# A change to a kernel

A Trainium2 kernel in Tile for eight cores. Each change is traced through the code before it is run; then its result is given, and at the end why.

## The inputs

From the reference program:

~~~python
D_MODEL = 1024
BATCH = 1
SEQ = 1024
DEPTH = 1
DEC_BATCH = 1
DEC_SEQ = 2048
PAST_LEN = 128
D_MIX = 2 * D_MODEL
D_FOURIER = D_MIX // 4
N_FGROUPS = 8
F_GROUP = D_FOURIER // N_FGROUPS
D_SSM = D_MIX - D_FOURIER
HEAD_DIM = 64
N_HEADS = D_SSM // HEAD_DIM
N_BC_GROUPS = 4
HEADS_PER_GROUP = N_HEADS // N_BC_GROUPS
D_STATE = 128
D_CONV = 5
CONV_PAD = D_CONV // 2
CONV_DIM = D_SSM + 2 * N_BC_GROUPS * D_STATE
CHUNK = 128
D_PLE = 256
D_IN_PROJ = 2 * D_FOURIER + D_SSM + CONV_DIM + 2 * N_HEADS
EPS = 1e-6
kernel_name = 'hybrid_fnet_ssd_bidir_encoder'
_drawn_inputs = setup_float32
def setup_float32(seed: int = 0) -> dict:
    key = jax.random.key(0)
    ks = jax.random.split(key, 20)
    nrm = jax.random.normal
    return {
        'x_prompt': nrm(ks[0], (BATCH, SEQ, D_MODEL), jnp.float32),
        'x_sample': nrm(ks[1], (DEC_BATCH, DEC_SEQ, D_MODEL), jnp.float32),
        'p_prompt': nrm(ks[2], (DEPTH, BATCH, SEQ, D_PLE), jnp.float32),
        'p_sample': nrm(ks[3], (DEPTH, DEC_BATCH, DEC_SEQ, D_PLE), jnp.float32),
        'norm_w': 1.0 + 0.02 * nrm(ks[4], (DEPTH, D_MODEL), jnp.float32),
        'w_in': nrm(ks[5], (DEPTH, D_MODEL, D_IN_PROJ), jnp.float32) * D_MODEL ** -0.5,
        'w_fmix': nrm(ks[6], (DEPTH, N_FGROUPS, F_GROUP, F_GROUP), jnp.float32) * F_GROUP ** -0.5,
        'conv_w': nrm(ks[7], (DEPTH, D_CONV, CONV_DIM), jnp.float32) * D_CONV ** -0.5,
        'conv_b': 0.02 * nrm(ks[8], (DEPTH, CONV_DIM), jnp.float32),
        'a_log_f': jnp.log(jax.random.uniform(ks[9], (DEPTH, N_HEADS), jnp.float32, 1.0, 16.0)),
        'a_log_b': jnp.log(jax.random.uniform(ks[10], (DEPTH, N_HEADS), jnp.float32, 1.0, 16.0)),
        'dt_bias_f': _dt_bias(ks[11]),
        'dt_bias_b': _dt_bias(ks[12]),
        'd_skip': 1.0 + 0.1 * nrm(ks[13], (DEPTH, N_HEADS), jnp.float32),
        'ssd_norm_w': 1.0 + 0.02 * nrm(ks[14], (DEPTH, D_SSM), jnp.float32),
        'w_out': nrm(ks[15], (DEPTH, D_MIX, D_MODEL), jnp.float32) * D_MIX ** -0.5,
        'w_ple_in': nrm(ks[16], (DEPTH, D_PLE, D_MODEL), jnp.float32) * D_PLE ** -0.5,
        'w_ple_gate': nrm(ks[17], (DEPTH, D_MODEL, D_MODEL), jnp.float32) * D_MODEL ** -0.5,
        'final_norm_w': 1.0 + 0.02 * nrm(ks[18], (D_MODEL,), jnp.float32),
    }
def setup_float32(seed=0):
    import zlib
    import numpy as np
    out = dict(_drawn_inputs(seed))
    spreads = {}
    factors = {'norm_w': 3.143,
     'conv_b': 9.105,
     'ssd_norm_w': 16.015,
     'final_norm_w': 8.399,
     'd_skip': 8.0}
    for name, (base, spread) in spreads.items():
        noise = np.random.default_rng([zlib.crc32(name.encode()), seed]).standard_normal(out[name].shape)
        drawn = base * np.exp(spread * noise) if base else spread * noise
        out[name] = __import__('jax').numpy.asarray(drawn.astype(out[name].dtype))
    for name, factor in factors.items():
        out[name] = (out[name] * factor).astype(out[name].dtype)
    return out
def setup_inputs():
    return {k: jnp.asarray(v).astype(jnp.bfloat16) for k, v in setup_float32(0).items()}
~~~

## The kernel

This version passes the check below.

~~~python
import numpy as np
import ml_dtypes
import concourse.bass as bass
import concourse.tile as tile
from concourse import mybir
BF = mybir.dt.bfloat16
F32 = mybir.dt.float32
ACTF = mybir.ActivationFunctionType
ALU = mybir.AluOpType
PSUM = bass.MemoryType.PSUM
EPS = 1e-6
ALLC = [list(range(8))]
def input_shard_spec():
    return {}
def _consts(nc):
    bf = ml_dtypes.bfloat16
    j = np.arange(128)[:, None]
    l = np.arange(128)[None, :]
    m = np.stack([(j <= l), (j >= l), (j > l), (j < l), (j == l), np.ones((128, 128))], 1)
    masks = nc.inline_tensor(m.astype(bf), name="c_masks")
    c = np.arange(4)[:, None, None]
    mm = np.arange(512)[None, :, None]
    k = np.arange(512)[None, None, :]
    th = 2 * np.pi * (((c + 4 * mm) * k) % 2048) / 2048.0
    t = np.stack([np.cos(th), np.sin(th)], 1)
    t = t.reshape(4, 2, 4, 128, 512).transpose(3, 0, 2, 1, 4)
    dft = nc.inline_tensor(np.ascontiguousarray(t).astype(bf), name="c_dft")
    tp = np.ascontiguousarray(t[:, :, 0:2, :, 0:512:2])
    dftp = nc.inline_tensor(tp.astype(bf), name="c_dftp")
    a = np.arange(64)
    ph = 2 * np.pi * ((a[:, None] * a[None, :]) % 64) / 64.0
    ch = np.concatenate([np.cos(ph), -np.sin(ph)], 1) / 8.0
    chan = nc.inline_tensor(ch.astype(np.float32).astype(bf), name="c_chan")
    return masks, dft, dftp, chan
def kernel(tc, ins, outs):
    nc = tc.nc
    V, S, G, T = nc.vector, nc.scalar, nc.gpsimd, nc.tensor
    seqs = [("x_prompt", "p_prompt", 1024, 0), ("x_sample", "p_sample", 2048, 1)]
    c_masks, c_dft, c_dftp, c_chan = _consts(nc)
    pid = nc.partition_id()
    grp = pid // 2
    from contextlib import ExitStack
    es = ExitStack()
    with es:
        const = es.enter_context(tc.sbuf_pool(name="const", bufs=1))
        ov = es.enter_context(tc.sbuf_pool(name="ov", bufs=1))
        work = es.enter_context(tc.sbuf_pool(name="work", bufs=2))
        psA = es.enter_context(tc.psum_pool(name="psA", bufs=2))
        psB = es.enter_context(tc.psum_pool(name="psB", bufs=2))
        psC = es.enter_context(tc.psum_pool(name="psC", bufs=2))
        psD = es.enter_context(tc.psum_pool(name="psD", bufs=2))
        KB = 1024
        W = ov.tile([128, 8, 774], BF, name="W", offset=56 * KB)
        win = ins["w_in"]
        xTs = {}
        def load_xT(o, b):
            xT = ov.tile([128, 8, 512], BF, name="xT", bufs=2, offset=69 * KB)
            nc.sync.dma_start_transpose(out=xT[:], in_=o.x[0, b * 512:(b + 1) * 512, :])
            xTs[o.q, b] = xT
        xtoks = {}
        def load_xtok(o, b, eng=None):
            for i in range(4):
                xt = xtoks[o.q, b, i] = const.tile([128, 1024], BF, name="xtok", bufs=4)
                (eng or nc.sync).dma_start(out=xt[:], in_=o.x[0, b * 512 + i * 128:b * 512 + (i + 1) * 128, :])
        def wseg(eng, o, n, src):
            eng.dma_start(out=W[:, :, o:o + n],
                          in_=win[0, :, bass.ds(src, n)].rearrange("(k p) n -> p k n", p=128))
        class Q:
            pass
        qs = []
        for q, (xn, pn, N, si) in enumerate(seqs):
            o = Q()
            o.x, o.p, o.N, o.nch, o.nb, o.q = ins[xn], ins[pn], N, N // 128, N // 512, q
            qs.append(o)
        P, M = qs
        normw = const.tile([128, 8], BF, name="normw")
        normwf = const.tile([128, 8], F32, name="normwf")
        masks = const.tile([128, 6, 128], BF, name="masks")
        U, LO, SUF, PRE, ID, ONE = [masks[:, i, :] for i in range(6)]
        nh = const.tile([128, 4], F32, name="nh")
        def wscale(lo, hi):
            for k in range(8):
                V.tensor_scalar(W[:, k, lo:hi], W[:, k, lo:hi], normwf[:, k:k + 1], None, ALU.mult)
        def load_start():
            load_xT(M, 0)
            nc.scalar.dma_start(out=normw[:], in_=ins["norm_w"][0, :].rearrange("(k p) -> p k", p=128),
                                allow_slow_non_contiguous=True)
            wseg(nc.scalar, 0, 128, 2560 + 192 * pid)
            load_xtok(M, 0, nc.scalar)
            nc.scalar.dma_start(out=masks[:], in_=c_masks[:])
            wseg(nc.sync, 128, 64, 2560 + 128 + 192 * pid)
            wseg(nc.sync, 192, 64, 512 + 64 * pid)
            wseg(nc.sync, 256, 128, 4096 + 128 * grp)
            wseg(nc.sync, 384, 128, 4608 + 128 * grp)
            wseg(nc.sync, 512, 192, 1024 + 192 * pid)
            wseg(nc.sync, 704, 64, 64 * pid)
            wseg(nc.sync, 768, 3, 5120 + 3 * pid)
            wseg(nc.sync, 771, 3, 5144 + 3 * pid)
            V.tensor_copy(normwf[:], normw[:])
            G.memset(nh[:], -0.5)
            setup_loads()
            wscale(0, 128)
            wscale(128, 256)
        dtb = Aneg = dsk = cwT = cbr = diag = Gm = None
        cwr = hv = wf = chan = None
        def setup_loads():
            nonlocal cwr, cbr, hv, wf, chan
            cwr = const.tile([5, 448], BF, name="cwr")
            cw = ins["conv_w"]
            cb = ins["conv_b"]
            csegs = [(0, 192, 192 * pid), (192, 128, 1536 + 128 * grp), (320, 128, 2048 + 128 * grp)]
            cbr = const.tile([1, 448], BF, name="cbr")
            for o, n, src in csegs:
                G.dma_start(out=cwr[:, o:o + n], in_=cw[0, :, bass.ds(src, n)])
                G.dma_start(out=cbr[:, o:o + n], in_=cb[0:1, bass.ds(src, n)])
            hv = const.tile([128, 15], BF, name="hv")
            for i, nm in enumerate(["dt_bias_f", "dt_bias_b", "a_log_f", "a_log_b", "d_skip"]):
                G.dma_start(out=hv[:, 3 * i:3 * i + 3],
                            in_=ins[nm][0:1, bass.ds(3 * pid, 3)].partition_broadcast(128))
            wf = const.tile([64, 64], BF, name="wf")
            G.dma_start(out=wf[:], in_=ins["w_fmix"][0, bass.ds(pid, 1), :, :].rearrange("o c d -> (o c) d"))
            chan = const.tile([64, 128], BF, name="chan")
            G.dma_start(out=chan[:], in_=c_chan[:])
        def setup1():
            nonlocal dtb, Aneg, dsk
            dtb = const.tile([128, 6], F32, name="dtb")
            V.tensor_copy(dtb[:], hv[:, 0:6])
            Aneg = const.tile([128, 6], F32, name="Aneg")
            S.activation(Aneg[:], hv[:, 6:12], ACTF.Exp)
            V.tensor_scalar(Aneg[:], Aneg[:], -1.0, None, ALU.mult)
            dsf = const.tile([128, 3], F32, name="dsf")
            V.tensor_copy(dsf[:], hv[:, 12:15])
            dsk = const.tile([128, 3, 128], BF, name="dsk")
            for h in range(3):
                V.tensor_scalar(dsk[:, h, :], ID, dsf[:, h:h + 1], None, ALU.mult)
        def setup2():
            nonlocal cwT, diag
            cwT = const.tile([128, 4, 6], F32, name="cwT")
            diag = const.tile([128, 4, 5, 128], BF, name="diag")
            for i, (o, n) in enumerate([(0, 128), (128, 64), (192, 128), (320, 128)]):
                pt = psB.tile([128, 2, 8], BF, tag="b", name="pt_cw")
                T.transpose(pt[0:n, 0, 0:5], cwr[:, o:o + n], masks[0:5, 4, 0:5])
                T.transpose(pt[0:n, 1, 0:1], cbr[:, o:o + n], masks[0:1, 4, 0:1])
                V.tensor_copy(cwT[0:n, i, 0:5], pt[0:n, 0, 0:5])
                V.tensor_copy(cwT[0:n, i, 5:6], pt[0:n, 1, 0:1])
                for k in range(5):
                    V.tensor_scalar(diag[0:n, i, k, 0:n], masks[0:n, 4, 0:n], cwT[0:n, i, k:k + 1], None, ALU.mult)
        buildG = None
        def setup3():
            nonlocal Gm, buildG
            pg = psB.tile([128, 128], F32, tag="b", name="pg")
            T.matmul(pg[64:128, 0:64], chan[:, 0:64], wf[:], start=True, stop=True)
            T.matmul(pg[64:128, 64:128], chan[:, 64:128], wf[:], start=True, stop=True)
            pgs = work.tile([128, 128], F32, name="ri")
            S.copy(pgs[64:128, :], pg[64:128, :])
            Gm = const.tile([128, 2, 4, 256], BF, name="Gm")
            lay = [[(0, 1), (0, 1), (1, 1), (1, 1)], [(0, 1), (1, 1), (1, 1), (0, -1)],
                   [(0, 1), (0, -1), (1, 1), (1, -1)], [(0, 1), (1, -1), (1, 1), (0, 1)]]
            def build():
                for q, N in enumerate((1024, 2048)):
                    for c in range(4):
                        for i, (w, sg) in enumerate(lay[c]):
                            G.tensor_scalar(Gm[64:128, q, c, 64 * i:64 * i + 64], pgs[64:128, 64 * w:64 * w + 64],
                                            float(sg) / float(np.sqrt(N)), None, ALU.mult)
                            yield 1
            buildG = build()
        dft = ov.tile([128, 4, 4, 2, 512], BF, name="dft", offset=0)
        dftp = const.tile([128, 4, 2, 2, 256], BF, name="dftp")
        wple = const.tile([128, 2, 1024], BF, name="wple")
        ssw = const.tile([128, 16], BF, name="ssw")
        fnw = const.tile([128, 1024], BF, name="fnw")
        L = {}
        def load_dft():
            for c in range(4):
                nc.sync.dma_start(out=dft[:, c], in_=c_dft[:, c])
            nc.sync.dma_start(out=dftp[:], in_=c_dftp[:])
        def load_small():
            G.memset(ssw[:], 1.0)
            snv = ins["ssd_norm_w"][0, :].rearrange("(r f) -> f r", f=192)
            sswv = ssw[:].rearrange("p (r two) -> p r two", two=2)
            nc.sync.dma_start(out=sswv[:, :, 0], in_=snv[0:128, :], allow_slow_non_contiguous=True)
            nc.sync.dma_start(out=sswv[0:64, :, 1], in_=snv[128:192, :], allow_slow_non_contiguous=True)
            nc.sync.dma_start(out=wple[:], in_=ins["w_ple_in"][0].rearrange("(k p) n -> p k n", p=128))
            nc.sync.dma_start(out=fnw[:], in_=ins["final_norm_w"][:].unsqueeze(0).partition_broadcast(128))
        def load_wout():
            wout = L["wout"] = ov.tile([128, 16, 1024], BF, name="wout", offset=0)
            wo = ins["w_out"]
            for r in range(8):
                b = 512 + 192 * r
                nc.sync.dma_start(out=wout[:, 2 * r, :], in_=wo[0, b:b + 128, :])
                nc.sync.dma_start(out=wout[0:64, 2 * r + 1, :], in_=wo[0, b + 128:b + 192, :])
                nc.sync.dma_start(out=wout[64:128, 2 * r + 1, :], in_=wo[0, 64 * r:64 * r + 64, :])
        def load_wgate():
            wgate = L["wgate"] = ov.tile([128, 8, 1024], BF, name="wgate", offset=32 * KB)
            nc.sync.dma_start(out=wgate[:], in_=ins["w_ple_gate"][0].rearrange("(k p) n -> p k n", p=128))
        for o in qs:
            q, N = o.q, o.N
            off = 32 * KB
            def big(shape, dt, name, nbytes):
                nonlocal off
                if q == 0:
                    return const.tile(shape, dt, name=name)
                t = ov.tile(shape, dt, name=name, offset=off)
                off += nbytes
                return t
            o.C = big([128, N], BF, f"C{q}", 2 * N)
            o.u = big([128, N + 4], BF, f"u{q}", 2 * N + 64)
            o.sz = big([128, o.nch, 256], BF, f"sz{q}", 512 * o.nch)
            o.Sb = big([128, o.nch, 192], BF, f"Sb{q}", 384 * o.nch)
            V.memset(o.u[:, 0:2], 0.0)
            V.memset(o.u[:, N + 2:N + 4], 0.0)
            o.dt = const.tile([128, o.nch, 6], F32, name=f"dt{q}")
            o.a = const.tile([128, o.nch, 6], BF, name=f"a{q}")
            o.ey = const.tile([128, o.nch, 6], F32, name=f"ey{q}")
            o.dec = const.tile([128, o.nch, 6], F32, name=f"dec{q}")
            o.hf = const.tile([128, 192], F32, name=f"hf{q}")
            o.hb = const.tile([128, 192], F32, name=f"hb{q}")
            o.ysend = const.tile([128, o.nch, 258], BF, name=f"ys{q}")
            o.B, o.xs, o.pr, o.rs, o.R = {}, {}, {}, {}, {}
        def sq1(o, b, i):
            if i == 0:
                o.rs[b] = work.tile([128, 4], F32, name="ss", bufs=3)
            xt = xtoks.pop((o.q, b, i))
            S.activation(xt[:], xt[:], ACTF.Square, accum_out=o.rs[b][:, i:i + 1])
        def rfin_a(o, b):
            ss = o.rs[b]
            rstd = work.tile([128, 4], F32, name="rstd", bufs=4)
            V.tensor_scalar(rstd[:], ss[:], 1.0 / 1024, EPS, ALU.mult, ALU.add)
            G.tensor_tensor(rstd[:], rstd[:], nh[:, 0:4], ALU.pow)
            rb = work.tile([128, 4, 128], BF, name="rb", bufs=1)
            for i in range(4):
                V.tensor_scalar(rb[:, i, :], ONE, rstd[:, i:i + 1], None, ALU.mult)
            o.rs[b] = (rstd, rb)
        def rfin_b(o, b):
            rstd, rb = o.rs[b]
            rp = psC.tile([128, 512], F32, tag="c", name="rp")
            for i in range(4):
                T.matmul(rp[:, i * 128:(i + 1) * 128], rb[:, i, :], ID, start=True, stop=True)
            rrow = const.tile([128, 512], F32, name="rrow", bufs=2)
            S.copy(rrow[:], rp[:])
            o.rs[b] = (rstd, rrow)
        def stats(o, b):
            for i in range(4):
                sq1(o, b, i)
            rfin_a(o, b)
            rfin_b(o, b)
        pend = []
        def flush():
            for dst, src in pend:
                S.copy(dst, src)
            pend.clear()
        def in_proj(o, b, early=None):
            xT = xTs[o.q, b]
            pr = o.pr[b] = const.tile([128, 3, 516], BF, name="projr", bufs=3)
            if b == 0:
                V.memset(pr[:, :, 0:2], 0.0)
            else:
                G.tensor_copy(pr[:, :, 0:2], o.pr[b - 1][:, :, 512:514])
            if b == o.nb - 1:
                V.memset(pr[:, :, 514:516], 0.0)
            pps = {}
            def mm(t):
                pp = pps[t] = psA.tile([128, 512], F32, tag="a", name="pp")
                for k in range(8):
                    T.matmul(pp[:], W[:, k, t * 128:(t + 1) * 128], xT[:, k, :], start=(k == 0), stop=(k == 7))
            def evac(t):
                dst = o.u[:, 2 + b * 512:2 + (b + 1) * 512] if t == 1 else pr[:, max(0, t - 1), 2:514]
                V.tensor_tensor(dst, pps[t][:], o.rs[b][1][:], ALU.mult)
            for t in range(4):
                if not (early and t < 2):
                    mm(t)
                elif t == 0:
                    mm(0)
                    mm(1)
                    early()
                evac(t)
                if t == 3 and b > 0:
                    G.tensor_copy(o.pr[b - 1][:, :, 514:516], pr[:, :, 2:4])
                yield 1
            rstd = o.rs[b][0]
            for i in range(4):
                c = b * 4 + i
                pp = psA.tile([128, 262], F32, tag="a", name="ppt")
                for k in range(8):
                    T.matmul(pp[:], xT[:, k, i * 128:(i + 1) * 128], W[:, k, 512:774], start=(k == 0), stop=(k == 7))
                S.activation(o.sz[:, c, :], pp[:, 0:256], ACTF.Silu, scale=rstd[:, i:i + 1])
                flush()
                V.scalar_tensor_tensor(o.dt[:, c, :], pp[:, 256:262], rstd[:, i:i + 1], dtb[:], ALU.mult, ALU.add)
                yield 1
        def softp(o, b):
            cs = slice(b * 4, b * 4 + 4)
            S.activation(o.dt[:, cs, :], o.dt[:, cs, :], ACTF.Softplus)
            V.tensor_tensor(o.a[:, cs, :], o.dt[:, cs, :],
                            Aneg[:].unsqueeze(1).to_broadcast([128, 4, 6]), ALU.mult)
        def conv(o, b):
            pr = o.pr[b]
            for t in range(2):
                pc = psB.tile([128, 512], F32, tag="b", name="pc")
                for k in range(5):
                    T.matmul(pc[:], diag[:, 2 + t, k, :], pr[:, 1 + t, k:k + 512],
                             start=(k == 0), stop=(k == 4))
                if t == 0:
                    o.B[b] = work.tile([128, 512], BF, name="Bc")
                    dst = o.B[b][:]
                else:
                    dst = o.C[:, b * 512:(b + 1) * 512]
                S.activation(dst, pc[:], ACTF.Silu, bias=cwT[:, 2 + t, 5:6])
                yield 1
            o.xs[b] = work.tile([128, 4, 192], BF, name="xs")
            for i in range(4):
                c = b * 4 + i
                pc = psB.tile([128, 192], F32, tag="b", name="pcx")
                T.matmul(pc[:], masks[0:1, 5, :], cbr[:, 0:192], start=True, stop=False, skip_group_check=True)
                for k in range(5):
                    T.matmul(pc[:, 0:128], pr[:, 0, i * 128 + k:i * 128 + k + 128], diag[:, 0, k, :],
                             start=False, stop=(k == 4), skip_group_check=True)
                for k in range(5):
                    T.matmul(pc[:, 128:192], o.u[0:64, c * 128 + k:c * 128 + k + 128], diag[0:64, 1, k, 0:64],
                             start=False, stop=(k == 4), skip_group_check=True)
                S.activation(o.xs[b][:, i, :], pc[:], ACTF.Silu)
                yield 1
        def mkR(o, c):
            R = o.R[c] = work.tile([128, 2, 3, 128], BF, name="R", bufs=3)
            for d, m in enumerate((U, LO)):
                G.tensor_tensor(R[:, d], m.unsqueeze(1).to_broadcast([128, 3, 128]),
                                o.a[:, c, 3 * d:3 * d + 3].unsqueeze(2).to_broadcast([128, 3, 128]), ALU.mult)
        def intra(o, b, nxt=None, fill=None, ahead=False):
            cs = slice(b * 4, b * 4 + 4)
            pd = psC.tile([128, 3, 4, 6], F32, tag="c", name="pd")
            for d, (m_in, m_ex) in enumerate([(U, SUF), (LO, PRE)]):
                hs = slice(3 * d, 3 * d + 3)
                T.matmul(pd[:, 0, :, hs], m_in, o.a[:, cs, hs], start=True, stop=True, skip_group_check=True)
                T.matmul(pd[:, 1, :, hs], m_ex, o.a[:, cs, hs], start=True, stop=True, skip_group_check=True)
            T.matmul(pd[:, 2], ONE, o.a[:, cs, :], start=True, stop=True, skip_group_check=True)
            S.activation(o.ey[:, cs, :], pd[:, 0], ACTF.Exp)
            S.activation(o.dec[:, cs, :], pd[:, 2], ACTF.Exp)
            wgt = work.tile([128, 4, 2, 6], BF, name="wgt")
            S.activation(wgt[:, :, 1, :], pd[:, 1], ACTF.Exp)
            V.tensor_tensor(wgt[:, :, 1, :], wgt[:, :, 1, :], o.dt[:, cs, :], ALU.mult)
            V.tensor_copy(wgt[:, :, 0, :], o.dt[:, cs, :])
            pb = psB.tile([128, 4, 128], BF, tag="b", name="pb")
            for i in range(4):
                c = b * 4 + i
                T.transpose(pb[:, i, :], o.B[b][:, i * 128:(i + 1) * 128], ID)
            Bt = work.tile([128, 4, 128], BF, name="Bt")
            S.copy(Bt[:], pb[:])
            pcb = psA.tile([128, 4, 128], F32, tag="a", name="pcb")
            for i in range(4):
                c = b * 4 + i
                T.matmul(pcb[:, i, :], o.B[b][:, i * 128:(i + 1) * 128], o.C[:, c * 128:(c + 1) * 128],
                         start=True, stop=True)
            cbm = work.tile([128, 4, 2, 128], BF, name="cbm")
            V.tensor_tensor(cbm[:], pcb[:].unsqueeze(2).to_broadcast([128, 4, 2, 128]),
                            masks[:, 0:2, :].unsqueeze(1).to_broadcast([128, 4, 2, 128]), ALU.mult)
            Es = {}
            def expo(i):
                c = b * 4 + i
                R = o.R.pop(c)
                pse = psC.tile([128, 3, 128], F32, tag="c", name="pse")
                T.matmul(pse[:], SUF, R[:, 0], start=True, stop=False)
                T.matmul(pse[:], PRE, R[:, 1], start=False, stop=True)
                E = Es[i] = work.tile([128, 3, 128], BF, name="E", bufs=3)
                S.activation(E[:], pse[:], ACTF.Exp)
            def chunk_a(i):
                c = b * 4 + i
                E = Es[i]
                GG = work.tile([128, 2, 3, 128], BF, name="GG")
                V.tensor_tensor(GG[:], E[:].unsqueeze(1).to_broadcast([128, 2, 3, 128]),
                                cbm[:, i].unsqueeze(2).to_broadcast([128, 2, 3, 128]), ALU.mult)
                XX = work.tile([128, 2, 6, 64], BF, name="XX")
                xsv = o.xs[b][:, i, :].rearrange("p (h d) -> p h d", h=3)
                for v, eng in ((1, G), (0, V)):
                    eng.tensor_tensor(XX[:, v].rearrange("p (d h) e -> p d h e", d=2),
                                      xsv.unsqueeze(1).to_broadcast([128, 2, 3, 64]),
                                      wgt[:, i, v].rearrange("p (d h) -> p d h", d=2).unsqueeze(3).to_broadcast([128, 2, 3, 64]),
                                      ALU.mult)
                return GG, XX
            def chunk_b(i, GG, XX):
                c = b * 4 + i
                pS = psD.tile([128, 384], F32, tag="d", name="pS")
                T.matmul(pS[:], Bt[:, i, :], XX[:, 1].rearrange("p h d -> p (h d)"), start=True, stop=True)
                pend.append((o.Sb[:, c, :], pS[:, 192:384]))
                if c > 0:
                    po = psC.tile([128, 3, 64], F32, tag="c", name="pof")
                    T.matmul(po[:].rearrange("p h d -> p (h d)"), o.C[:, c * 128:(c + 1) * 128], o.Hf[:], start=True, stop=True)
                py = psD.tile([128, 192], F32, tag="d", name="py")
                for h in range(3):
                    T.matmul(py[:, 64 * h:64 * h + 64], dsk[:, h, :], o.xs[b][:, i, 64 * h:64 * h + 64],
                             start=True, stop=False, skip_group_check=True)
                    for d in range(2):
                        T.matmul(py[:, 64 * h:64 * h + 64], GG[:, d, h, :], XX[:, 0, 3 * d + h, :],
                                 start=False, stop=(d == 1), skip_group_check=True)
                yd = o.ysend[:, c, 0:192]
                if c == 0:
                    V.memset(o.hf[:], 0.0)
                    S.copy(yd, py[:])
                else:
                    t = work.tile([128, 3, 64], BF, name="tf")
                    V.tensor_tensor(t[:], po[:], o.ey[:, c, 0:3].unsqueeze(2).to_broadcast([128, 3, 64]), ALU.mult)
                    V.tensor_tensor(yd, py[:], t[:].rearrange("p h d -> p (h d)"), ALU.add)
                if c < o.nch - 1:
                    for h in range(3):
                        hs = slice(64 * h, 64 * h + 64)
                        V.scalar_tensor_tensor(o.hf[:, hs], o.hf[:, hs], o.dec[:, c, h:h + 1], pS[:, hs],
                                               ALU.mult, ALU.add)
                    o.Hf = work.tile([128, 192], BF, name="Hf")
                    V.tensor_copy(o.Hf[:], o.hf[:])
            expo(0)
            for i in range(4):
                t3 = chunk_a(i)
                if i < 2:
                    mkR(o, b * 4 + i + 2)
                if ahead and i < 3:
                    expo(i + 1)
                    flush()
                if fill:
                    fill(i)
                if not ahead and i < 3:
                    expo(i + 1)
                flush()
                if nxt and i == 3:
                    rfin_a(*nxt)
                chunk_b(i, *t3)
                if nxt and i < 2:
                    sq1(*nxt, 2 * i)
                    sq1(*nxt, 2 * i + 1)
        def fourierZ(o):
            nkt = o.N // 512
            Z = o.Z = const.tile([128, 4, nkt, 256], BF, name="Z", tag="Z")
            for c in range(4):
                for kh in range(nkt // 2):
                    pz = psA.tile([128, 2, 256], F32, tag="a", name="pz")
                    for kt in range(2):
                        s0 = 2 + c + 512 * (2 * kh + kt)
                        T.matmul(pz[:, kt], o.u[64:128, s0:s0 + 509:4], Gm[64:128, o.q, c, :], start=True, stop=True)
                    if (c + kh) % 2:
                        S.copy(Z[:, c, 2 * kh:2 * kh + 2, :], pz[:])
                    else:
                        V.tensor_copy(Z[:, c, 2 * kh:2 * kh + 2, :], pz[:])
                    yield 1
        def fourierK(o):
            nkt = o.N // 512
            Z = o.Z
            tab = dft if nkt == 4 else dftp
            for j in range(nkt):
                pf = psB.tile([128, 256], F32, tag="b", name="pf")
                for half in range(2):
                    lst = [(c, kt, s) for c in ((0, 2), (1, 3))[half] for kt in range(nkt) for s in range(2)]
                    for n, (c, kt, s) in enumerate(lst):
                        k0 = 128 * j
                        T.matmul(pf[:, 128 * half:128 * half + 128],
                                 tab[:, c, kt, s, k0:k0 + 128],
                                 Z[:, c, kt, 128 * s:128 * s + 128],
                                 start=(n == 0), stop=(n == len(lst) - 1), skip_group_check=True)
                ri = work.tile([128, 128], F32, name="ri")
                S.copy(ri[:], pf[:, 128:256])
                yy = work.tile([128, 4, 64], F32, name="yy", bufs=1)
                V.tensor_tensor(yy[:, 0:2].rearrange("p a b -> p (a b)"), pf[:, 0:128], ri[:], ALU.add)
                V.tensor_tensor(yy[:, 2:4].rearrange("p a b -> p (a b)"), pf[:, 0:128], ri[:], ALU.subtract)
                V.tensor_tensor(o.ysend[:, j::nkt, 192:256], yy[:], o.sz[:, j::nkt, 192:256], ALU.mult)
                yield 1
        def hstep(o, c):
            if c <= 0:
                return
            if c == o.nch - 1:
                V.tensor_copy(o.hb[:], o.Sb[:, c, :])
            else:
                for h in range(3):
                    hs = slice(64 * h, 64 * h + 64)
                    V.scalar_tensor_tensor(o.hb[:, hs], o.hb[:, hs], o.dec[:, c, 3 + h:4 + h], o.Sb[:, c, hs],
                                           ALU.mult, ALU.add)
            o.Hb[c - 1] = work.tile([128, 192], BF, name="Hb", bufs=4)
            G.tensor_copy(o.Hb[c - 1][:], o.hb[:])
        def run(g, n=1000):
            for _ in range(n):
                if next(g, None) is None:
                    break
        def outputs(o, hi, lo):
            if hi == o.nch:
                o.Hb = {}
                hstep(o, hi - 1)
                hstep(o, hi - 2)
            for c in range(hi - 1, lo - 1, -1):
                ys = o.ysend[:, c, 0:192]
                hstep(o, c - 2)
                if c < o.nch - 1:
                    po = psD.tile([128, 3, 64], F32, tag="d", name="po")
                    T.matmul(po[:].rearrange("p h d -> p (h d)"), o.C[:, c * 128:(c + 1) * 128],
                             o.Hb.pop(c)[:], start=True, stop=True)
                    t = work.tile([128, 3, 64], BF, name="tb")
                    V.tensor_tensor(t[:], po[:], o.ey[:, c, 3:6].unsqueeze(2).to_broadcast([128, 3, 64]), ALU.mult)
                    V.tensor_tensor(ys, ys, t[:].rearrange("p h d -> p (h d)"), ALU.add)
                G.tensor_tensor(ys, ys, o.sz[:, c, 0:192], ALU.mult)
                yield 1
        def sumsq(o, hi, lo):
            for c in range(hi - 1, lo - 1, -1):
                sqs = work.tile([128, 192], BF, name="sqs")
                S.activation(sqs[:], o.ysend[:, c, 0:192], ACTF.Square,
                             accum_out=o.ysend[:, c, 256:258].bitcast(F32))
                yield 1
        def a2a(o, half, rnd):
            if rnd == 1:
                Y = work.tile([128, 8, 258], BF, name="Y", bufs=1)
            else:
                Y = ov.tile([128, 8, 258], BF, name="YA", offset=64 * KB)
            with tc.collective(replica_groups=ALLC, shared_outs=[Y[:]], sems=1) as cc:
                (recv,) = cc.sems
                inc = cc.remote_dma_broadcast_einops(Y[:].bitcast(mybir.dt.int32), o.ysend[:, 8 * half:8 * half + 8, :].bitcast(mybir.dt.int32), remote_sem=recv,
                                                     rearrange="R p S f -> S p R f")
                cc.wait_inc(recv, 16, acquire=[Y[:]])
            return Y
        def bload(o, half):
            xr = const.tile([128, 1024], BF, name="xtok", bufs=4)
            row = (8 * half + pid) * 128
            nc.sync.dma_start(out=xr[:], in_=o.x[0, bass.ds(row, 128), :])
            pr = work.tile([128, 256], BF, name="pr", bufs=2)
            nc.sync.dma_start(out=pr[:], in_=o.p[0, 0, bass.ds(row, 128), :])
            return xr, pr
        def body(late, o, half, Y, ld, tail=False):
            wout, wgate = L["wout"], L["wgate"]
            xr, pr = ld
            pT = late.tile([128, 2, 128], BF, name="pT", bufs=1)
            def trp():
                pt = psB.tile([128, 2, 128], BF, tag="b", name="ptP")
                for i in range(2):
                    T.transpose(pt[:, i, :], pr[:, 128 * i:128 * i + 128], ID)
                S.copy(pT[:], pt[:])
            if tail:
                trp()
            sv = Y[:, :, 256:258].bitcast(F32).rearrange("p (g t) o -> p g (t o)", t=2)
            gs = late.tile([128, 4], F32, name="gs")
            V.tensor_tensor(gs[:], sv[:, :, 0], sv[:, :, 1], ALU.add)
            V.tensor_scalar(gs[:], gs[:], 1.0 / 384, EPS, ALU.mult, ALU.add)
            G.tensor_tensor(gs[:], gs[:], nh[:, 0:4], ALU.pow)
            for r in range(8):
                V.tensor_scalar(Y[:, r, 0:192], Y[:, r, 0:192], gs[:, r // 2:r // 2 + 1], None, ALU.mult)
            yield 1
            YT = ov.tile([128, 16, 128], BF, name="YT", offset=69 * KB)
            h = ov.tile([128, 1024], F32, name="h", offset=73 * KB)
            hb = ov.tile([128, 1024], BF, name="hbf", tag="hbf", offset=79 * KB)
            phs = []
            def tr(q4):
                pt = psB.tile([128, 4, 128], BF, tag="b", name="ptY")
                for i in range(4):
                    kk = q4 * 4 + i
                    T.transpose(pt[:, i, :], Y[:, kk // 2, 128 * (kk % 2):128 * (kk % 2) + 128], ID)
                V.tensor_tensor(YT[:, q4 * 4:q4 * 4 + 4, :], pt[:],
                                ssw[:, q4 * 4:q4 * 4 + 4].unsqueeze(2).to_broadcast([128, 4, 128]), ALU.mult)
            def mm(n, k0, k1):
                if k0 == 0:
                    phs.append(psA.tile([128, 512], F32, tag="a", name="ph"))
                for k in range(k0, k1):
                    T.matmul(phs[n][:], YT[:, k, :], wout[:, k, 512 * n:512 * n + 512], start=(k == 0), stop=(k == 15))
            def res(n):
                ns = slice(512 * n, 512 * n + 512)
                V.tensor_tensor(h[:, ns], phs[n][:], xr[:, ns], ALU.add)
                S.copy(hb[:, ns], h[:, ns])
            def gate(n, k0, k1, ns):
                if k0 == 0:
                    pgs2.append(psA.tile([128, 512], F32, tag="a", name="pg2"))
                for k in range(k0, k1):
                    T.matmul(pgs2[n][:, 0:ns.stop - ns.start], hT[:, k, :], wgate[:, k, ns],
                             start=(k == 0), stop=(k == 7))
            def ple(n):
                pl = psC.tile([128, 512], F32, tag="c", name="pl")
                for k in range(2):
                    T.matmul(pl[:], pT[:, k, :], wple[:, k, 512 * n:512 * n + 512], start=(k == 0), stop=(k == 1))
                return pl
            def tanh(n, ns):
                w = ns.stop - ns.start
                gt = ov.tile([128, 512], F32, name="gt", offset=81 * KB)
                S.activation(gt[:, 0:w], pgs2[n][:, 0:w], ACTF.Tanh, scale=0.5)
                return gt
            def mixin(n, ns, pl, gt):
                w = ns.stop - ns.start
                V.scalar_tensor_tensor(gt[:, 0:w], gt[:, 0:w], 1.0, pl, ALU.add, ALU.mult)
                V.scalar_tensor_tensor(h[:, ns], gt[:, 0:w], 0.5, h[:, ns], ALU.mult, ALU.add)
                S.activation(gt[:, 0:w], h[:, ns], ACTF.Square, accum_out=s2[:, n:n + 1])
            pgs2, pls = [], []
            if tail:
                tr(0)
                for q4 in range(4):
                    if q4 < 3:
                        tr(q4 + 1)
                    mm(0, 4 * q4, 4 * q4 + 4)
                    if q4 == 0:
                        pls.append(ple(0))
                    if q4 < 3:
                        mm(1, 4 * q4, 4 * q4 + 4)
                        yield 1
                res(0)
                mm(1, 12, 16)
                res(1)
                pls.append(ple(1))
                yield 1
            else:
                for q4 in range(4):
                    tr(q4)
                    if q4 % 2:
                        yield 1
                trp()
                for n in range(2):
                    for q4 in range(4):
                        mm(n, 4 * q4, 4 * q4 + 4)
                        if q4 == 3:
                            res(n)
                        yield 1
            hT = ov.tile([128, 8, 128], BF, name="hT", offset=77 * KB)
            for q4 in range(2):
                pt = psB.tile([128, 4, 128], BF, tag="b", name="ptH")
                for i in range(4):
                    kk = q4 * 4 + i
                    T.transpose(pt[:, i, :], hb[:, 128 * kk:128 * kk + 128], ID)
                S.copy(hT[:, q4 * 4:q4 * 4 + 4, :], pt[:])
            yield 1
            cuts = [(0, 512), (512, 768), (768, 1024)] if tail else [(0, 512), (512, 1024)]
            s2 = late.tile([128, 3], F32, name="s2")
            for n, (lo, hi) in enumerate(cuts):
                gate(n, 0, 4, slice(lo, hi))
                yield 1
                gate(n, 4, 8, slice(lo, hi))
                pl = pls[lo // 512] if tail else ple(n)
                gt = tanh(n, slice(lo, hi))
                yield 1
                mixin(n, slice(lo, hi), pl[:, lo % 512:lo % 512 + hi - lo], gt)
                yield 1
            rs = late.tile([128, 1], F32, name="rs")
            V.tensor_tensor(rs[:], s2[:, 0:1], s2[:, 1:2], ALU.add)
            if tail:
                V.tensor_tensor(rs[:], rs[:], s2[:, 2:3], ALU.add)
            V.tensor_scalar(rs[:], rs[:], 1.0 / 1024, EPS, ALU.mult, ALU.add)
            G.tensor_tensor(rs[:], rs[:], nh[:, 0:1], ALU.pow)
            if tail:
                last(o, half, h, rs)
                return
            om = const.tile([128, 1024], BF, name="xtok", bufs=4)
            S.mul(om[:], h[:], rs[:, 0:1])
            yield 1
            V.tensor_tensor(om[:], om[:], fnw[:], ALU.mult)
            bcast(o, half, om)
        def last(o, half, h, rs):
            og_t = ov.tile([128, 2, 8, 512], BF, name="og", offset=48 * KB)
            with tc.collective(replica_groups=ALLC, shared_outs=[og_t[:]], sems=2) as cc:
                for n in range(2):
                    ns = slice(512 * n, 512 * n + 512)
                    om = const.tile([128, 1024], BF, name="xtok", bufs=4)
                    V.scalar_tensor_tensor(om[:, 0:512], h[:, ns], rs[:, 0:1], fnw[:, ns], ALU.mult, ALU.mult)
                    cc.remote_dma_broadcast_einops(og_t[:, n], om[:, 0:512], remote_sem=cc.sems[n],
                                                   repeat="R p f -> S p R f")
                for n in range(2):
                    cc.wait_inc(cc.sems[n], 16, acquire=[og_t[:, n]])
            ovw = outs[o.q][0, 1024 * half:1024 * half + 1024, :].rearrange("(r p) f -> p r f", p=128)
            for n in range(2):
                nc.sync.dma_start(out=ovw[:, :, 512 * n:512 * n + 512], in_=og_t[:, n])
        def bcast(o, half, om):
            og_t = ov.tile([128, 8, 1024], BF, name="og", offset=48 * KB)
            with tc.collective(replica_groups=ALLC, shared_outs=[og_t[:]], sems=1) as cc:
                (recv,) = cc.sems
                cc.remote_dma_broadcast_einops(og_t[:], om[:], remote_sem=recv, repeat="R p f -> S p R f")
                cc.wait_inc(recv, 16, acquire=[og_t[:]])
            ovw = outs[o.q][0, 1024 * half:1024 * half + 1024, :].rearrange("(r p) f -> p r f", p=128)
            nc.sync.dma_start(out=ovw, in_=og_t[:])
        def mix(*gens):
            tot = max(n for _, n in gens)
            done = [0] * len(gens)
            for k in range(1, tot + 1):
                for x, (g, n) in enumerate(gens):
                    want = (k * n + tot - 1) // tot
                    run(g, want - done[x])
                    done[x] = want
            for g, n in gens:
                run(g)
        late = work
        with tc.manual_schedule(engines={mybir.EngineType.Activation, mybir.EngineType.SP, mybir.EngineType.PE,
                                         mybir.EngineType.Pool}):
            def soft(o, b):
                softp(o, b)
                mkR(o, 4 * b)
                mkR(o, 4 * b + 1)
            with tc.manual_schedule(engines={mybir.EngineType.DVE}):
                load_start()
                def early():
                    stats(M, 0)
                    wscale(256, 384)
                ip = in_proj(M, 0, early)
                run(ip, 1)
                load_xtok(M, 1)
                load_xT(M, 1)
                run(ip, 1)
                wscale(384, 512)
                run(ip, 2)
                wscale(512, 774)
                for i in range(4):
                    sq1(M, 1, i)
                setup1()
                rfin_a(M, 1)
                run(ip)
                rfin_b(M, 1)
                load_xtok(M, 2)
                load_xT(M, 2)
                setup2()
                for i in range(4):
                    sq1(M, 2, i)
                ip = in_proj(M, 1)
                run(ip, 4)
                rfin_a(M, 2)
                load_xtok(M, 3)
                run(ip)
                rfin_b(M, 2)
                setup3()
                load_dft()
                softp(M, 0)
                softp(M, 1)
                mkR(M, 0)
                mkR(M, 1)
                run(buildG, 8)
                load_xT(M, 3)
                run(conv(M, 0))
                ip = in_proj(M, 2)
                intra(M, 0, (M, 3), lambda i: run(ip, i < 3))
                run(buildG, 8)
                mkR(M, 4)
                mkR(M, 5)
                run(ip, 1)
                load_xtok(P, 0)
                load_small()
                run(ip)
                load_xT(P, 0)
                rfin_b(M, 3)
                run(conv(M, 1))
                ip = in_proj(M, 3)
                intra(M, 1, (P, 0), lambda i: run(ip, i < 3))
                run(buildG)
                soft(M, 2)
                run(ip, 1)
                load_xtok(P, 1)
                run(ip)
                load_xT(P, 1)
                rfin_b(P, 0)
                run(conv(M, 2))
                ip = in_proj(P, 0)
                intra(M, 2, (P, 1), lambda i: run(ip, i < 3))
                soft(M, 3)
                run(ip, 1)
                run(ip)
                rfin_b(P, 1)
                mix((conv(M, 3), 6), (fourierZ(M), 8))
                ip = in_proj(P, 1)
                intra(M, 3, None, lambda i: run(ip, i < 3))
                run(ip, 1)
            flush()
            fk = fourierK(M)
            oM, sM = outputs(M, 16, 0), sumsq(M, 16, 0)
            c0, c1 = conv(P, 0), conv(P, 1)
            fills = [(ip, 1)] * 4 + [(fk, 1)] * 4 + [(c0, 1)] * 6 + [(c1, 1)] * 6
            Y0 = None
            for k, (g, n) in enumerate(fills):
                run(oM, 1)
                run(g, n)
                if k == 3:
                    run(ip)
                    softp(P, 0)
                    softp(P, 1)
                    mkR(P, 0)
                    mkR(P, 1)
                if k == 7:
                    run(fk)
                    load_wout()
                if k >= 4:
                    run(sM, 1)
                if k == 12:
                    Y0 = a2a(M, 1, 0)
                    ld0 = bload(M, 1)
                if k == 15:
                    load_wgate()
            run(c0)
            run(c1)
            run(oM)
            g0 = body(late, M, 1, Y0, ld0)
            run(g0, 1)
            st = {}
            def fill0(i):
                if i == 0:
                    run(sM)
                    st["Y1"] = a2a(M, 0, 1)
                    st["ld1"] = bload(M, 0)
                if i < 3:
                    run(g0, (1, 5, 4)[i])
                else:
                    run(fourierZ(P))
                    st["g1"] = body(late, M, 0, st["Y1"], st["ld1"])
                    run(st["g1"], 2)
            intra(P, 0, None, fill0, True)
            mkR(P, 4)
            mkR(P, 5)
            g1 = st["g1"]
            sched = [[(g0, 1), (g1, 1)], [(g0, 3)], [(g0, 9)], [(g1, 4)]]
            def fill1(i):
                for g, n in sched[i]:
                    run(g, n)
            intra(P, 1, None, fill1, True)
            flush()
            fk = fourierK(P)
            ob, sP = outputs(P, 8, 0), sumsq(P, 8, 0)
            pieces = [fk, g1, g1, fk, g1, g1, g1, g1]
            for k in range(8):
                run(ob, 1)
                run(pieces[k], 1)
                if k >= 1:
                    run(sP, 1)
            run(ob)
            run(fk)
            run(sP)
            Y2 = a2a(P, 0, 2)
            ld2 = bload(P, 0)
            run(g1, 1)
            with tc.manual_schedule(engines={mybir.EngineType.DVE}):
                g2 = body(late, P, 0, Y2, ld2, True)
                run(g1, 3)
                run(g2, 2)
                run(g1, 2)
                run(g2, 1)
                run(g1)
                run(g2)
~~~

## The check

Each version is built for the chip and then run in the instruction-level simulator with its race detector on. The run must end, and the outputs must be finite and agree with the reference within bounds. A version can fail by a data race, a semaphore race, a deadlock, NaN or inf, wrong values, a read of memory that it has not written, or a refusal by the build. The simulator fills memory that was never written with NaN and refuses most reads of bytes that still belong to an earlier tile. Tile gives a tile its slot at its first write; tiles of one tag take their slots in the order in which the code first writes them, while other ready work may be reordered; a deadlock over slots is found when the kernel is built.

## Change 1, to the kernel above

~~~diff
--- before.py
+++ after.py
@@ -413,6 +413,8 @@
                 if ahead and i < 3:
                     expo(i + 1)
                     flush()
+                if ahead and i == 3:
+                    flush()
                 if fill:
                     fill(i)
                 if not ahead and i < 3:
@@ -568,7 +570,10 @@
                 return pl
             def tanh(n, ns):
                 w = ns.stop - ns.start
-                gt = ov.tile([128, 512], F32, name="gt", offset=81 * KB)
+                if n == 0 or not tail:
+                    gt = ov.tile([128, 512], F32, name="gt", offset=81 * KB)
+                else:
+                    gt = ov.tile([128, 256], F32, name=f"gt{n}", offset=(82 + n) * KB)
                 S.activation(gt[:, 0:w], pgs2[n][:, 0:w], ACTF.Tanh, scale=0.5)
                 return gt
             def mixin(n, ns, pl, gt):
@@ -623,13 +628,19 @@
                 gt = tanh(n, slice(lo, hi))
                 yield 1
                 mixin(n, slice(lo, hi), pl[:, lo % 512:lo % 512 + hi - lo], gt)
+                if tail and n == 1:
+                    rs0 = late.tile([128, 1], F32, name="rs0")
+                    V.tensor_tensor(rs0[:], s2[:, 0:1], s2[:, 1:2], ALU.add)
+                    V.tensor_scalar(rs0[:], rs0[:], 1.0 / 1024, EPS, ALU.mult, ALU.add)
                 yield 1
             rs = late.tile([128, 1], F32, name="rs")
-            V.tensor_tensor(rs[:], s2[:, 0:1], s2[:, 1:2], ALU.add)
             if tail:
-                V.tensor_tensor(rs[:], rs[:], s2[:, 2:3], ALU.add)
-            V.tensor_scalar(rs[:], rs[:], 1.0 / 1024, EPS, ALU.mult, ALU.add)
-            G.tensor_tensor(rs[:], rs[:], nh[:, 0:1], ALU.pow)
+                V.scalar_tensor_tensor(rs[:], s2[:, 2:3], 1.0 / 1024, rs0[:], ALU.mult, ALU.add)
+                G.tensor_tensor(rs[:], rs[:], nh[:, 0:1], ALU.pow)
+            else:
+                V.tensor_tensor(rs[:], s2[:, 0:1], s2[:, 1:2], ALU.add)
+                V.tensor_scalar(rs[:], rs[:], 1.0 / 1024, EPS, ALU.mult, ALU.add)
+                G.tensor_tensor(rs[:], rs[:], nh[:, 0:1], ALU.pow)
             if tail:
                 last(o, half, h, rs)
                 return
@@ -794,7 +805,7 @@
             mkR(P, 4)
             mkR(P, 5)
             g1 = st["g1"]
-            sched = [[(g0, 1), (g1, 1)], [(g0, 3)], [(g0, 9)], [(g1, 4)]]
+            sched = [[(g0, 1), (g1, 1)], [(g0, 3)], [(g0, 4)], [(g0, 9), (g1, 4)]]
             def fill1(i):
                 for g, n in sched[i]:
                     run(g, n)
@@ -802,7 +813,7 @@
             flush()
             fk = fourierK(P)
             ob, sP = outputs(P, 8, 0), sumsq(P, 8, 0)
-            pieces = [fk, g1, g1, fk, g1, g1, g1, g1]
+            pieces = [fk, g1, g1, fk, g1, g1, ob, ob]
             for k in range(8):
                 run(ob, 1)
                 run(pieces[k], 1)
@@ -813,7 +824,7 @@
             run(sP)
             Y2 = a2a(P, 0, 2)
             ld2 = bload(P, 0)
-            run(g1, 1)
+            run(g1, 3)
             with tc.manual_schedule(engines={mybir.EngineType.DVE}):
                 g2 = body(late, P, 0, Y2, ld2, True)
                 run(g1, 3)
~~~

### Trace

1. The hunks in order.
- `intra`: an extra `flush()` at i == 3 when `ahead`. It touches `pend`, `o.Sb`, the psD tiles `pS` and the ScalarE queue.
- `tanh`: in the tail, n = 1 and 2 take new `ov` tiles `gt1` and `gt2`, 256 F32 wide, at (82+n) KB.
- `body`: new `rs0` in `late`, written after `mixin(1)`; `rs` in the tail comes from one `scalar_tensor_tensor`.
- `sched`: g0 gets 4 steps at i = 2 and the rest at i = 3, before g1's 4.
- `pieces`: the last two g1 entries become `ob`.
- `run(g1, 1)` becomes `run(g1, 3)` after `ld2`.

2. Early flush. Does the copy run before its source exists, or free a bank too early? At i = 3 `pend` holds one pair, `(o.Sb[:, c, :], pS[:, 192:384])` from `chunk_b(2)`, whose matmul into `pS` was emitted earlier. The copy waits for that matmul, and no wait behind it depends on `fill(3)`. The psD order is pS0, py0, pS1, py1 and so on over two slots. If pS3 takes pS2's slot, both pS2 readers, the copy and the `o.hf` update, are already emitted. The later `flush()` finds an empty list. For i < 3 nothing changes, and chunk 3's pair goes out in the next `intra` or in the explicit `flush()`.

3. Bytes of the new `gt` tiles. YT is 69 to 73 KB, h 73 to 77, hT 77 to 79, hbf 79 to 81, gt 81 to 83. `gt1` is 1024 bytes at 83 to 84 KB, `gt2` 84 to 85 KB. The only other tile there is `xT`, two slots of 8 KB from 69 to 85 KB. Its last readers are the matmuls of `in_proj(P, 1)`, ended by `run(ip)` at k == 3, long before g2. The pool's end stays at 85 KB. Widths: cuts 1 and 2 give w = 256, so `gt[:, 0:w]` covers the tile exactly; cut 0 keeps 512. `tanh` writes before `mixin` reads the same object. These bytes are closed by `run(ip)`.

4. Could distinct names collide on one tag with different offsets? `big` makes tiles through one variable `t` under different names and offsets, the same form as here, so these do not collide either.

5. Space, since `rs0` adds two slots in `work`, 64 bytes with 32-byte padding. Const sums to: xtok 8192; normw, normwf, nh, masks 1632; cwr, cbr, hv, wf, chan 2208; dtb, Aneg, dsf, dsk, cwT, diag 6080; Gm 4096; dftp 8192; wple, ssw, fnw 6176; P's C, u, sz, Sb 11296; dt, a, ey, dec 2016; hf and hb 3072; ysend 12384; rrow 4096; projr 9312; Z 8192. That is 86944.
Work comes to 38336 with `rs0` (largest: R 4608, Y 4128, cbm 4096, xs, GG and XX 3072 each). Ov is 87040. The total is 212320 against about 208 KiB, leaving about 500 bytes. The Trainium skill's SBUF page calls 208 KiB approximate, so a small doubt remains.

6. `rs0` arithmetic. It is (s0+s1)/1024 + EPS, then `rs` = s2·(1/1024) + rs0, the same sum as before. Columns 0 and 1 of `s2` are written by the two `Square` accumulators before `rs0` reads them. Column 2 is written by `mixin(2)` before `rs` reads it. `rs0` is set only under `tail and n == 1`, read only under `tail`, and three cuts guarantee n == 1. Operands are SBUF F32 [128,1] on VectorE, legal. DVE order is fixed here: `rs0` waits on Square(1), which waits on `mixin(1)`. tanh(2) follows Square(1) on ScalarE, and no edge leads back.

7. Step counts for a non-tail `body`: 1 after gs, 2 and 3 for `tr`, 4 to 11 for `mm`, 12 hT, 13 to 18 for two cuts, 19 after `S.mul(om...)`, then `bcast`. For g0: 1, then 1+5+4 gives 11, then 12, 15; the new 4 gives 19 at i = 2. At i = 3 the 9 ends it with the `fnw` product and `bcast`. For g1: 2, 3, then 7 at i = 3. Pieces now give four more, 11; `run(g1, 3)` gives 14. The old path gave 13 and then 14, so the tail meets the same state: 17, 19, end.

8. Does g1 at i = 3 overwrite anything g0 still needs? g1's steps 4 to 7 write pT (one slot), psA `ph`, h and hbf. g0's last `pT` read is ple(1) in step 17. Its last h read is the `S.mul` in step 19. Both are emitted at i = 2. `gs` and `rs` have two slots. g1's YT was written earlier, after g0's last `mm`, step 11. Both bodies' readers come first, so every slot wait points backwards in queue order.

9. psC and psA around the moved steps. At i = 2: pse(3), then ple(1) in step 17, then pof. pof takes pse(3)'s slot, freed by its Exp; ple(1) is freed by `mixin(1)`, step 18, still in i = 2. psA: the two `pgs2` tiles are read by tanh before g1's `ph` tiles. The only displaced parts are the `fnw` product and `bcast`, whose collective is now behind `chunk_a(3)`'s Pool multiply, which needs no result of the collective.

10. The later `bcast`. `og` lies at 48 to 64 KB over old sz1, Sb1 and W, all finished. The order of collectives stays a2a M1, a2a M0, bcast g0, a2a P, bcast g1, last, and is equal on all cores. xtok order of first writes stays ld0, ld1, om0, ld2, om1, so `ld2` gets the same free slot. How the builder places `wait_inc` is not printed, but no work that the broadcast needs follows it.

11. The `ob, ob` pieces. `outputs(P, 8, 0)` yields c = 7 to 0. k = 0 to 5 does 7 to 2; k = 6 does c = 1 and c = 0; k = 7 finds it exhausted, which `run` tolerates. sP trails: k = 1 handles chunk 7, k = 6 chunk 2, k = 7 chunk 1, and `run(sP)` chunk 0. Does any square precede its gating? No: each chunk's `G.tensor_tensor` is emitted earlier. `Hb` has four slots with at most three waiting, and each `po` is freed by its own VectorE multiply. `a2a(P, 0, 2)` still follows `run(sP)`.

12. g1 steps 12 to 14 after `a2a`. They read hb, written by `res` in steps 7 and 11, and write hT and gt, whose earlier g0 users ended. YA's new remote write needs Y0's readers, g0's gs and `tr`, done early; g1 uses the separate work tile Y. Nothing g1 does here is needed by the exchange.

13. Weighing: no fault was found. The riskiest access is `gt1`/`gt2` in former `xT` bytes, closed by `run(ip)` at k == 3; the second is the margin of about 500 bytes. The forecast is a pass.

Verdict before the run: it passes the check (chance of passing: 90 in 100).

### Result

The version passed the check.

## Why change 1 passed

A near version deadlocked:

~~~text
concourse.bass_interp.DeadlockException: Deadlock detected!
Tile pT_3319 (needed by I-3323, InstTensorCopy from kernel.py::529) is waiting for a slot of tag 'pT' (without tag= or offset=, a tile's tag is its name) of pool 'work' (bufs=1); all of that tag's slots are held by pT_2803.
If the tiles on a line above must be live at the same time, raise bufs= for their tag or give some of them another tag.
Core 0, ins I-3357, InstMatmult from kernel.py::572 deadlocked waiting for instruction I-3323, InstTensorCopy from kernel.py::529 to complete in instruction I-3357
[cut]
~~~

From that version to this one:

~~~diff
--- before.py
+++ after.py
@@ -534,8 +534,5 @@
             V.tensor_tensor(gs[:], sv[:, :, 0], sv[:, :, 1], ALU.add)
             V.tensor_scalar(gs[:], gs[:], 1.0 / 384, EPS, ALU.mult, ALU.add)
-            if tail:
-                V.tensor_scalar(gs[:], gs[:], -0.5, None, ALU.pow)
-            else:
-                G.tensor_tensor(gs[:], gs[:], nh[:, 0:4], ALU.pow)
+            G.tensor_tensor(gs[:], gs[:], nh[:, 0:4], ALU.pow)
             for r in range(8):
                 V.tensor_scalar(Y[:, r, 0:192], Y[:, r, 0:192], gs[:, r // 2:r // 2 + 1], None, ALU.mult)
@@ -640,5 +637,5 @@
             if tail:
                 V.scalar_tensor_tensor(rs[:], s2[:, 2:3], 1.0 / 1024, rs0[:], ALU.mult, ALU.add)
-                V.tensor_scalar(rs[:], rs[:], -0.5, None, ALU.pow)
+                G.tensor_tensor(rs[:], rs[:], nh[:, 0:1], ALU.pow)
             else:
                 V.tensor_tensor(rs[:], s2[:, 0:1], s2[:, 1:2], ALU.add)
@@ -828,5 +825,5 @@
             Y2 = a2a(P, 0, 2)
             ld2 = bload(P, 0)
-            run(g1, 2)
+            run(g1, 3)
             with tc.manual_schedule(engines={mybir.EngineType.DVE}):
                 g2 = body(late, P, 0, Y2, ld2, True)
~~~

The easiest place to break is the single `pT` slot, `bufs=1`, at the handover from `g1` to `g2`. In a tail body `trp()` comes first, so `run(g2, 2)` writes `pT` and emits `ple(0)`. A non-tail body last reads `pT` in `ple(1)`, its step 17.

In this version `g1` stands at 2 after `fill0`, 7 after `fill1` and 11 after the four `g1` pieces. `run(g1, 3)` brings it to 14, and `run(g1, 3)` in the DVE block to 17. `ple(1)` is therefore emitted before `g2` starts. The old kernel reached 14 as 13 + 1.

With `run(g1, 2)` the near version reaches only 13, then 16. `g2` then asks for `pT` while `g1` still owes `ple(1)`. The message says pT_3319 waits for the slot held by pT_2803, and that matmul I-3357 waits for copy I-3323. Counted from the hunk that begins at line 534, line 529 is the `S.copy` in `trp` and line 572 the matmul in `ple`, so I-3357, which waits for the copy into pT_3319, belongs to `g2`'s `ple(0)`. PE is in `tc.manual_schedule`, so `g1`'s `ple(1)` stands behind it on that queue: a cycle. The two pow hunks play no part in it.

The message shows only that the slot was still held by pT_2803; that a slot is freed only after all of its holder's uses is how Tile releases a tile, and the step counts come from the code.

On a chip. No chip run of this version is shown, and a pass in the simulator leaves that open.

The trace in hindsight. The forecast was right. Step 7 decided it: its counts 14, 17, 19 are correct and place `ple(1)` before `g2`. It did not say that `g2` takes the one `pT` slot next; step 8 checked that slot only between `g0` and `g1`, and step 13 ranked `gt1`/`gt2` riskiest.

Step 11 is false in "at most three waiting": at c = 6 `hstep(o, c - 2)` adds `Hb[3]` before `o.Hb.pop(c)`, so four are held, exactly `bufs=4`.

The sum of 212320 bytes recounts. The build settles the margin of about 500 bytes and the new names at their offsets for this checker. Step 10 left the placing of `wait_inc` open; it executes nothing and holds later accesses of the acquired buffers.

To carry over. When steps of interleaved generators are moved under a manual schedule, recount each one's position and check that the last reader of every one-slot tag is emitted before the next generator writes that tag.
